# Layer with gated delta heads, latent attention and split-fp32 projections

A Trainium2 kernel in Tile, and a series of changes to it. Each change is traced through the code, then its result is given.

The kernel computes one layer on 768 tokens: a gated delta-rule branch, a latent attention branch, and the projections that join them, with the fp32 operands of the projections split into an F32R high part and low part so that three matmuls make one product. `seven` forms 2 × 2 block products from seven half-width products per step, reading weights from `self.w7` and activations from `self.sx`. Python generators interleave the emission: `mm` adds each matmul's cost to `self.clock`, `run` steps the spawned tasks whose time has come at every yield of the main generator, and a number that a task yields is a pause on that clock. Tile orders reads and writes in the order in which they are emitted, so a task that produces an operand must emit its writes before the main generator emits the matmul that reads them. `here_on` also ties the operations of `combine` behind the last matmul emitted so far.

## The inputs

The reference program's inputs, by name, type and shape:

~~~text
x_prompt: float32 [1, 256, 2048]
x_sample: float32 [1, 512, 2048]
norm_in: float32 [1, 2048]
w_in: float32 [1, 2048, 11360]
conv_w: float32 [1, 5, 3072]
a_log_f: float32 [1, 8]
dt_bias_f: float32 [1, 8]
a_log_b: float32 [1, 8]
dt_bias_b: float32 [1, 8]
o_norm_a: float32 [1, 128]
q_a_norm: float32 [1, 1536]
w_q_b: float32 [1, 1536, 1536]
kv_a_norm: float32 [1, 512]
w_kv_b: float32 [1, 512, 2048]
w_pa: float32 [1, 1024, 2048]
w_pb: float32 [1, 1024, 2048]
w_out: float32 [1, 2048, 2048]
norm_f: float32 [2048]
~~~

## The kernel

This version passes the check below. Parts that the changes do not touch are left out, as marked.

~~~python
from contextlib import ExitStack
import numpy as np
import concourse.bass as bass
import concourse.tile as tile
from concourse import mybir
F32 = mybir.dt.float32
F32R = mybir.dt.float32r
AF = mybir.ActivationFunctionType
ALU = mybir.AluOpType
AX = mybir.AxisListType
PSUM = bass.MemoryType.PSUM
DRAM = bass.MemoryType.DRAM
P = 128
T = 768
NS = 512
D = 2048
KT = D // P
H = 8
NCH = T // P
SEQS = ((0, 1, 2, 3), (4, 5))
EPS = 1e-6
HALVES = ((0, 512), (512, 256))
HT = T // 2
CW = 512
WAIT = 2300.0
STEP = 3000.0
PACE = 48000.0
PAUSE = 1000.0
LAST = 9
OTHERS = range(80, 88)
FIRST = 6
def order():
    conv, lat = list(range(0, 24, 2)), list(range(32, 48, 2))
    silu, rest = [24, 26, 28, 30, 48, 50, 52, 54], list(range(56, OTHERS[0], 2))
    out, between = lat[:FIRST], lat[FIRST:] + silu + rest
    for c in conv:
        out += [c, between.pop(0)]
    return out + between
PAIRS = order()
class Layer:
    def __init__(self, tc, a):
        self.tc, self.nc, self.a = tc, tc.nc, a
        self.es = ExitStack()
        self.lo_turn = 0
        self.clock = 0.0
        self.tasks = []
        self.count = 0
        self.last_pe = None
        self.heads_on = False
        self.nosync = mybir.DependencyInfo(mybir.DependencyClass.NoSync, mybir.DependencyReason.DATA)
    def pin(self, ins, cost):
        if self.last_pe is not None:
            pass
        self.last_pe = ins.ins.name
        self.clock += cost
    def here_on(self, ins):
        self.tc.add_manual_dep(ins.ins, self.last_pe, self.nosync, reason="order")
    def mm(self, out, lhsT, rhs, start, stop, **kw):
        ins = self.nc.tensor.matmul(out, lhsT, rhs, start=start, stop=stop, **kw)
        n, m = rhs.free_size(), lhsT.free_size()
        self.pin(ins, 2.5 + (max(n, 2 * m) if rhs.dtype == F32R else 4 * max(n, m)) / 2.4)
    def tr(self, out, in_, identity):
        self.pin(self.nc.tensor.transpose(out, in_, identity), 110)
    def spawn(self, gen, wait=0.0):
        self.count += 1
        self.tasks.append((self.clock + wait, self.count, gen))
    def step_tasks(self, force=False):
        if not self.tasks:
            return False
        t = min(self.tasks, key=lambda x: x[:2])
        if t[0] > self.clock:
# ... lines 72 to 81 left out
    def run(self, main):
        for want in main:
            while self.step_tasks():
                pass
            if want is not None:
                while not want():
                    assert self.step_tasks(True)
    def pool(self, name, bufs=1, space=None, es=None, side=None):
        kw = {k: v for k, v in (("space", space), ("side", side)) if v is not None}
        if space is None:
            kw["reuse_waits"] = "tile"
        return (es or self.es).enter_context(self.tc.tile_pool(name=name, bufs=bufs, **kw))
    def apsum(self):
        return self.aux.tile([P, 512], F32, name="aps", tag="a")
    def evt(self):
        return self.ev.tile([P, T], F32, name="evt", tag="ev", bufs=3)
    def setup(self):
# ... lines 99 to 101 left out
        cols = c.tile([P, a["cols"].shape[1]], F32, name="cols")
# ... lines 103 to 106 left out
        self.ngin = c.tile([P, KT], F32, name="ngin")
        nc.vector.tensor_scalar(self.ngin, self.gin, -1.0, None, op0=ALU.mult)
        self.eps = c.tile([P, 1], F32, name="eps")
        nc.vector.memset(self.eps, EPS)
        self.oa_d = self.dram.tile([H, P, T], F32, name="oa_d")
        self.sgb_d = self.dram.tile([H, P, T], F32, name="sgb_d")
        self.sma_d = self.dram.tile([16, P, T], F32, name="sma_d")
        self.smb_d = self.dram.tile([16, P, T], F32, name="smb_d")
        self.lat_d = self.dram.tile([16, P, T], F32, name="lat_d")
        self.qkv_d = self.dram.tile([24, P, T], F32, name="qkv_d")
        self.sga_d = self.dram.tile([H, P, T], F32, name="sga_d")
    def setup2(self):
        nc, a = self.nc, self.a
        c = self.gc = self.pool("gc", es=self.les)
        msk = c.tile([P, 5, P], F32, name="msk")
        nc.sync.dma_start(msk, a["consts"][:, 1:])
        self.mUI, self.mLI, self.SL, self.SU, self.ones = (msk[:, i, :] for i in range(5))
        self.minc = (self.mUI, self.mLI)
        mr = c.tile([P, 2, P], F32R, name="mr")
        nc.vector.tensor_copy(mr, msk[:, 2:4, :])
        self.mstrict = (mr[:, 0, :], mr[:, 1, :])
        self.dt = c.tile([P, 2, 16], F32, name="dt")
        nc.sync.dma_start(self.dt, a["dt"].partition_broadcast(P))
    def work_pools(self):
        self.les = ExitStack()
        self.ev = self.pool("ev")
        self.pes = ExitStack()
        self.main = self.pool("main", 2, PSUM, self.pes)
        self.aux = self.pool("aux", 4, PSUM, self.pes)
    SEVEN = ((0, 1, "A11"), (0, 2, "A12"), (1, 0, "S2"), (1, 2, "S3"), (1, 1, "S1"), (1, 3, "A22"), (0, 3, "S4"))
    def weights7(self, src):
        nc = self.nc
        raw = self.wp.tile([P, CW], F32, name="wraw", tag="wraw", bufs=3)
# ... lines 140 to 142 left out
        hi, lo = (self.wp.tile([P, CW], F32R, name=n, tag=n, bufs=3).rearrange("p (b c) -> p b c", b=4) for n in ("whi", "wlo"))
        nc.scalar.copy(hi[:, 1:], raw[:, 1:])
        nc.vector.tensor_tensor(lo[:, 1:], raw[:, 1:], hi[:, 1:].bitcast(F32), op=ALU.subtract)
        thi, tlo = (self.wq.tile([P, 4, P], F32R, name=n, bufs=2) for n in ("Thi", "Tlo"))
        t = self.scratch()
        tt = lambda o, x, y: nc.vector.tensor_tensor(o, x, y, op=ALU.subtract)
        tt(t[:, 1], raw[:, 0], raw[:, 1])
        tt(t[:, 2], raw[:, 3], raw[:, 0])
        tt(t[:, 0], raw[:, 3], t[:, 1])
        tt(t[:, 3], raw[:, 2], t[:, 0])
        nc.scalar.copy(thi, t)
        nc.gpsimd.tensor_tensor(tlo, t, thi.bitcast(F32), op=ALU.subtract)
        return (hi, lo), (thi, tlo)
    def seven(self, done, ahead):
        nc = self.nc
        n = len(self.sx)
        ps = [self.seven_ps.tile([P, 512], F32, name=f"P{i}")[:, :HT] for i in range(7)]
        for j in range(n):
            ahead()
            yield lambda: self.sx[j] is not None
            w = self.w7.pop(0)
            for p, (g, b, x) in zip(ps, self.SEVEN):
                hi, lo = w[g]
                xh, xl = self.sx[j][x]
                for i, (wt, xt) in enumerate(((hi, xh), (lo, xh), (hi, xl))):
                    self.mm(p, wt[:, b], xt, start=(j == 0 and i == 0), stop=(j == n - 1 and i == 2))
                    yield
            if j in self.after:
# ... lines 171 to 175 left out
        s1, s5 = s15[:, 0], s15[:, 1]
        nc.scalar.copy(s1, ps[0])
        add(nc.vector, f11, ps[1], s1)
        add(nc.vector, f12, ps[2], s1)
        add(nc.vector, f22, ps[3], f12)
        nc.scalar.copy(s5, ps[4])
        add(nc.vector, f21, ps[5], f22)
        add(nc.vector, f12, ps[6], f12)
        add(nc.gpsimd, f22, f22, s5)
        add(nc.gpsimd, f12, f12, s5)
        def finish():
            yield 4000
            for i in range(2):
                yield from done[i](f[i])
                yield 1000
        self.spawn(finish())
    def ordinary(self, done, ahead):
        nc = self.nc
        n = KT // 2
        ps = [self.seven_ps.tile([P, 512], F32, name=f"P{i}")[:, :HT] for i in range(4)]
        for j in range(n):
            ahead()
            w = [t.rearrange("p (b c) -> p b c", b=4) for t in self.w7.pop(0)]
            A, B, S = self.sxt[j]
            for k, parts in enumerate(((A, [t[:, 3] for t in S]), tuple([t[:, i] for t in B] for i in range(2)))):
                for t, x in enumerate(parts):
                    for f, b in enumerate(((1, 0), (2, 3))[k]):
                        for i, (l, r) in enumerate(((0, 0), (1, 0), (0, 1))):
                            self.mm(ps[2 * f + t], w[l][:, b], x[r], start=(j == k == i == 0), stop=(j == n - 1 and k == 1 and i == 2))
                        yield
        for i in range(2):
            f = self.sp.tile([P, T], F32, name="xb", bufs=2)
# ... lines 208 to 210 left out
    def combos(self, sp):
        nc, a = self.nc, self.a
        n = KT // 2
        for j in range(n):
            xa, xb = (sp.tile([P, T], F32, name=s, bufs=2) for s in ("xa", "xb"))
# ... lines 216 to 218 left out
            St = sp.tile([P, 2, HT], F32, name="St", bufs=2)
# ... lines 220 to 232 left out
        for j in range(n):
            xa = sp.tile([P, T], F32, name="xa", bufs=2)
# ... lines 235 to 239 left out
    def first_squares(self):
        for i in range(2):
            f = self.feature()[:, :T]
            self.nc.sync.dma_start(f, self.lat_d[i])
            yield 4000
            if i:
                self.nc.scalar.activation(f, f, AF.Square)
                self.nc.gpsimd.tensor_tensor(self.acc, self.acc, f, op=ALU.add)
            else:
                self.nc.scalar.activation(self.acc, f, AF.Square)
    def sums(self):
        nc, a = self.nc, self.a
        r2 = self.tq.tile([P, NCH, 4], F32, name="rcol2")
        for n in range(NCH):
            for i in range(4):
                xt = self.tq.tile([P, 512], F32, name="xtok", bufs=2)
# ... lines 256 to 263 left out
        for c0, m in ((0, 4), (4, 2)):
            bp = self.aux1.tile([P, 512], F32, name="bp")
# ... lines 266 to 272 left out
        self.pad = cv.tile([P, 776], F32, name="pad")
        nc.gpsimd.memset(self.pad, 0.0)
    def phase0(self, pairs):
# ... lines 276 to 281 left out
        two = lambda pool, sh, name: tuple(pool.tile(sh, F32R, name=name + x) for x in "hl")
        A = [two(self.xa, [P, HT], f"A{j}") for j in range(n)]
        B = [two(self.xa, [P, 2, HT], f"B{j}") for j in range(n)]
        S = {j: two(self.xa if j < 2 else sp, [P, 4, HT], f"S{j}") for j in list(range(2)) + list(reversed(range(2, n)))}
# ... lines 286 to 292 left out
        self.scratch = lambda: self.wq.tile([P, 4, P], F32, name="T", bufs=2)
# ... lines 294 to 296 left out
        steps = iter([(i, j) for i, _ in pairs for j in range(n)])
        def prepare():
            for i, j in [next(steps, (None, None))]:
                if i is not None:
                    self.w7.append((self.weights7 if i else self.weights)(a["w_in7"][i][:, j * CW:(j + 1) * CW]))
# ... lines 302 to 309 left out
        def ahead():
            prepare()
            if next(combos, 1) is not None:
                self.startup_done()
        def opened():
            self.startup_done = lambda: None
            ses.close()
            self.rstd = self.const.tile([P, T], F32, name="rstd")
            self.rcol = self.const.tile([P, NCH], F32, name="rcol")
            self.ident = self.const.tile([P, P], F32, name="ident")
            nc.sync.dma_start(self.ident, a["consts"][:, 0, :])
            self.sq = self.pool("sq", es=es)
            self.pair = lambda: self.sq.tile([P, 2, HT], F32, name="s15")
            self.feature = lambda: self.sq.tile([P, 776], F32, name="f", bufs=3)
            self.acc = self.sq.tile([P, T], F32, name="acc")
            self.vcol, self.qcol = (self.const.tile([P, NCH], F32, name=n) for n in ("vcol", "qcol"))
            self.one = self.const.tile([P, 1], F32, name="one")
# ... lines 327 to 349 left out
    def rest_of_x(self, k0, S):
        for k in (k0, k0 + 1):
            raw = self.pad[:, 388 * (k % 2):388 * (k % 2) + HT]
            self.nc.sync.dma_start(raw, self.a["xT"][k][:, HT:])
            hi, lo = (t[:, k % 4] for t in S[k // 4])
            self.halves(hi, lo, raw, self.gin[:, k:k + 1])
            self.C.append((hi, lo))
    def first_weights(self):
        m = 4 * 96
        self.w0 = [self.weights(self.a["w0"][:, c * m:(c + 1) * m], m) for c in range(2)]
    def weights(self, src, n=CW, eng=None):
        nc = self.nc
        raw = self.wp.tile([P, CW], F32, name="wraw", tag="wraw", bufs=3)
        nc.sync.dma_start(raw[:, :n], src)
        hi = self.wp.tile([P, CW], F32R, name="whi", tag="whi", bufs=3)
        lo = self.wp.tile([P, CW], F32R, name="wlo", tag="wlo", bufs=3)
# ... lines 366 to 371 left out
    def project(self, src, nkt, xs, m=P, chunks=None):
        ps = self.main.tile([P, 1024], F32, name="ps", tag="ps")
# ... lines 374 to 383 left out
    def scaled(self, out, ps):
        m = out.shape[0]
        two = lambda t: t.rearrange("p (b c) -> p b c", b=2)
        self.nc.vector.tensor_tensor(two(out), two(ps)[:m, :, :HT], two(self.rstd)[:m], op=ALU.mult)
    def halves(self, dst_h, dst_l, src, g=None, eng=None):
        nc = self.nc
        if g is None:
            nc.scalar.copy(dst_h, src)
            (eng or nc.vector).tensor_tensor(dst_l, src, dst_h.bitcast(F32), op=ALU.subtract)
        else:
            nc.scalar.activation(dst_h, src, AF.Copy, scale=g)
            nc.vector.scalar_tensor_tensor(dst_l, src, g, dst_h.bitcast(F32), op0=ALU.mult, op1=ALU.subtract)
    def three(self, ps, lhs, rhs, ls, rs, start, stop):
        for i, (l, r) in enumerate(((0, 0), (0, 1), (1, 0))):
            self.mm(ps, lhs[l][ls], rhs[r][rs], start=(start and i == 0), stop=(stop and i == 2))
    def parts(self, t):
        return [(o, n, t[0][:, o:o + n], t[1][:, o:o + n]) for o, n in HALVES]
    def rows(self, col, out):
        for c0, m in ((0, 4), (4, 2)):
            ps = self.apsum()
            for n in range(c0, c0 + m):
                self.mm(ps[:, (n - c0) * P:(n - c0 + 1) * P], col[:, n:n + 1].broadcast_to([P, P]), self.ident, start=True, stop=True)
            self.nc.vector.tensor_copy(out[:, c0 * P:(c0 + m) * P], ps[:, :m * P])
    def latent_norm(self, ps, acc, n, col):
        nc, r = self.nc, self.rcol
        for c in range(NCH):
            self.mm(ps[:, c:c + 1], acc[:, c * P:(c + 1) * P], self.one, start=True, stop=True)
        nc.vector.tensor_tensor(col, ps[:, :NCH], r, op=ALU.mult)
        nc.vector.tensor_tensor(col, col, r, op=ALU.mult)
        nc.scalar.activation(col, col, AF.Sqrt, bias=self.eps, scale=1.0 / n)
        nc.vector.reciprocal(col, col)
        nc.vector.tensor_tensor(col, col, r, op=ALU.mult)
    def gates(self, ps):
# ... lines 417 to 419 left out
        self.krope = self.dram.tile([64, T], F32, name="krope")
# ... lines 421 to 426 left out
        e, u, d, r, av = (gt.tile([P, NCH, 16], F32, name="gate" + n) for n in ("e", "u", "d", "r", "a"))
        gcol = c.tile([P, NCH, 16], F32, name="gcol")
        self.bcol = c.tile([P, NCH, 16], F32, name="bcol")
# ... lines 430 to 435 left out
        nc.vector.tensor_scalar(u, e, 1.0, None, op0=ALU.add)
        nc.vector.scalar_tensor_tensor(d, u, -1.0, e, op0=ALU.add, op1=ALU.subtract)
        nc.vector.reciprocal(r, u)
        nc.vector.tensor_tensor(d, d, r, op=ALU.mult)
        nc.scalar.activation(u, u, AF.Ln)
        nc.vector.tensor_tensor(u, u, d, op=ALU.subtract)
        nc.vector.scalar_tensor_tensor(av, av, 0.0, u, op0=ALU.max, op1=ALU.add)
        nc.vector.scalar_tensor_tensor(gcol, av, -1.0, na, op0=ALU.mult, op1=ALU.mult)
        self.ghi = c.tile([P, NCH, 16], F32R, name="ghi")
        self.glo = c.tile([P, NCH, 16], F32R, name="glo")
        nc.vector.tensor_copy(self.ghi, gcol)
        nc.vector.tensor_tensor(self.glo, gcol, self.ghi.bitcast(F32), op=ALU.subtract)
        yield 10000
        cp = self.apsum()
        cv = cp[:, :288].rearrange("p (w n c) -> p w n c", w=6, n=NCH)
        for i, m in enumerate((self.mUI, self.mLI, self.SL, self.SU, self.ones, self.ones)):
            o = (i % 2) * 8
            self.mm(cv[:, i], m, gcol[:, :, o:o + 8], start=True, stop=True)
        ex = c.tile([P, 6, NCH, 8], F32, name="ex")
        nc.scalar.activation(ex, cv, AF.Exp)
        self.eg, self.dec, self.tot = ex[:, 0:2], ex[:, 2:4], ex[:, 4:6]
    def conv(self, ct, f):
# ... lines 458 to 462 left out
        acc = f[:, :772]
        nc.vector.tensor_scalar(acc, pad[:, 0:772], w[:, ct, 0:1], None, op0=ALU.mult)
        for k in range(1, 5):
            yield 1500
            nc.vector.scalar_tensor_tensor(acc, pad[:, k:k + 772], w[:, ct, k:k + 1], acc, op0=ALU.mult, op1=ALU.add)
        nc.scalar.activation(acc, acc, AF.Silu)
        nc.sync.dma_start(self.qkv_d[ct][:, 0:NS], f[:, 0:NS])
        nc.sync.dma_start(self.qkv_d[ct][:, NS:T], f[:, NS + 4:T + 4])
    def gdn_setup(self):
        nc, gp = self.nc, self.gp
        self.X = [gp.tile([P, NCH, P], F32, name=f"X{d}") for d in range(2)]
        self.W = [gp.tile([P, NCH, 64], F32, name=f"W{d}") for d in range(2)]
        for t in self.X + self.W:
            nc.gpsimd.memset(t, 0.0)
        self.V = gp.tile([P, 32, 32], F32, name="V")
    def gdn(self):
        nc, gp, heads, last = self.nc, self.gp, self.heads, -PACE
        for h in range(H):
            heads.append(dict(h=h, prev=heads[-1] if h else None, merged=0, left=4))
        self.spawn(self.gdn_ahead())
        for h, s in enumerate(heads):
            while h > 1 and not heads[h - 2].get("chained"):
                yield 500
            kq = s["kq"] = gp.tile([P, 2, T], F32, name="kq", bufs=2)
            for i, t in enumerate((8 + h, h)):
                nc.sync.dma_start(kq[:, i, :], self.qkv_d[t])
            yield 4000
            while not s.get("decayed") or self.clock < last + PACE or (h and not heads[h - 1].get("placed")):
                yield 500
            last = self.clock
# ... lines 493 to 496 left out
    def gdn_ahead(self):
        for h, s in enumerate(self.heads):
            while h > 2 and not self.heads[h - 3].get("done"):
                yield 500
            yield from self.gdn_decays(s)
    def gdn_inverse(self, s):
        gp = self.gp
        R = yield from self.gdn_blocks(s)
        while s["prev"] and not s["prev"].get("chained"):
            yield 300
        self.gdn_place(s, R)
        s["placed"] = True
        s["q1s"] = gp.tile([P, NCH, 32], F32, name="q1s")
        s["q2s"] = gp.tile([P, NCH, 64], F32, name="q2s")
# ... lines 511 to 513 left out
    def tposed(self, src):
        out = []
        for c0, n in ((0, 4), (4, 2)):
            ps = self.apsum()
            for i in range(n):
                self.tr(ps[:, i * P:(i + 1) * P], src[:, (c0 + i) * P:(c0 + i + 1) * P], self.ident)
            out.append((c0, n, ps[:, :n * P].rearrange("p (n c) -> p n c", c=P)))
        return out
    def gdn_decays(self, s):
        nc, gp, h = self.nc, self.gp, s["h"]
        E = s["E"] = gp.tile([P, 2, NCH, P], F32, name="E", bufs=3)
        for d in range(2):
            mask = self.minc[d].unsqueeze(1).broadcast_to([P, 3, P])
            for g0 in (0, 3):
                parts = []
                for src in (self.ghi, self.glo):
                    rh = gp.tile([P, 3, P], F32R, name="rh", tag="rh", bufs=3)
# ... lines 531 to 541 left out
    def gdn_front(self, s):
        nc, gp, h, kq = self.nc, self.gp, s["h"], s["kq"]
        small = lambda name, sh: gp.tile([P] + sh, F32, name=name, bufs=2)
        kT = kq[:, 0, :]
        ss = s["ss"] = small("ss", [2, NCH])
        ktok = s["ktok"] = gp.tile([P, NCH, P], F32, name="ktok", bufs=2)
# ... lines 548 to 560 left out
        E = s["E"]
        U = s["U"] = gp.tile([P, 2, NCH, P], F32, name="U", bufs=2)
        for n0 in range(0, NCH, 2):
# ... lines 564 to 570 left out
            qk = gp.tile([P, 3, P], F32, name="qk", tag="rh", bufs=3)[:, 0:2]
# ... lines 572 to 575 left out
    def gdn_values(self, s):
        nc, gp = self.nc, self.gp
        small = lambda name, sh: gp.tile([P] + sh, F32, name=name, bufs=2)
# ... lines 579 to 586 left out
        vT = gp.tile([P, T], F32, name="vT")
# ... lines 588 to 591 left out
        vs = s["vs"] = gp.tile([P, NCH, P], F32, name="vs")
# ... lines 593 to 595 left out
    def gdn_blocks(self, s):
        nc, gp = self.nc, self.gp
        U, X, W, V = s["U"], self.X, self.W, self.V
        Y = gp.tile([P, 16, 32], F32, name="Y")
        nc.sync.dma_start(Y, self.a["eye_rows"])
        PK = gp.tile([P, 32, 32], F32, name="PK")
# ... lines 602 to 610 left out
        spare = gp.tile([P, 2, 16, 32], F32, name="spare", tag="PK")
# ... lines 612 to 634 left out
    def gdn_merge(self, s, d):
# ... lines 636 to 641 left out
        for p in range(2):
            A, B = src(p), dst(p)
            for n in range(NCH):
                self.mm(q1[B, 32 * n:32 * n + 32], U[A, n, B], W[A, n, wc], start=True, stop=True, tile_position=(A.start, B.start))
        for p in range(2):
            B = dst(p)
# ... lines 648 to 650 left out
        for p in range(2):
            A, B = src(p), dst(p)
# ... lines 653 to 656 left out
        for p in range(2):
            A, B = src(p), dst(p)
# ... lines 659 to 662 left out
        A, B = slice(64 * d, 64 * d + 64), slice(64 * (1 - d), 64 * (1 - d) + 64)
# ... lines 664 to 678 left out
    def gdn_chain(self, s, q, d):
        nc, gp, h, o = self.nc, self.gp, s["h"], s["E"][:, d]
        chunks = SEQS[q] if d == 0 else SEQS[q][::-1]
        S = None
        for step, n in enumerate(chunks):
# ... lines 684 to 687 left out
            else:
# ... lines 689 to 691 left out
                r = gp.tile([P, P], F32, name=f"r{q}{d}", tag=f"r{q}{d}")
                nc.vector.scalar_tensor_tensor(r, p1[:, 0:P], self.eg[:, d, n, h:h + 1], s["vs"][:, n, :], op0=ALU.mult, op1=ALU.subtract)
                t = gp.tile([P, P], F32, name=f"t{q}{d}", tag=f"t{q}{d}")
# ... lines 695 to 698 left out
            vn = gp.tile([P, P], F32, name=f"vn{q}{d}", tag=f"r{q}{d}")
            nc.vector.tensor_scalar(vn, p2[:, 0:P], s["cc" if first else "ncc"][:, d, n:n + 1], None, op0=ALU.mult)
            if not last:
                kd = gp.tile([P, P], F32, name=f"kd{q}{d}", tag=f"t1{d}" if q else f"kd0{d}")
# ... lines 703 to 708 left out
            if not last:
                new = gp.tile([P, P], F32, name=f"S{q}{d}", bufs=2 - q)
# ... lines 711 to 714 left out
                S = new
# ... lines 716 to 724 left out
    def gdn_end(self, s):
# ... lines 726 to 728 left out
        rq = gp.tile([P, NCH], F32, name="rqs", bufs=2)
        nc.vector.tensor_scalar(rq, s["rq"], float(P) ** -0.5, None, op0=ALU.mult)
        so = gp.tile([P, NCH], F32, name="so", bufs=2)
        junk = gp.tile([P, P], F32, name="junk", tag="t00")
# ... lines 733 to 735 left out
        f = gp.tile([P, NCH], F32, name="f", bufs=2)
# ... lines 737 to 739 left out
        sga = gp.tile([P, T], F32, name="sga", tag="vT")
# ... lines 741 to 747 left out
    def done(self, t):
# ... lines 749 to 751 left out
        def plain(f):
# ... lines 753 to 765 left out
            if t in (43, 47):
# ... lines 767 to 769 left out
                ps = self.aux1.tile([P, 512], F32, name="bp")
# ... lines 771 to 789 left out
    def park(self, i):
        return self.lp.tile([P, T], F32R, name=f"L{i}", tag=f"L{i}")
# ... lines 792 to 800 left out
        def gdn(ps):
            yield from self.gates(ps)
            self.ges.close()
            self.gp = self.pool("gp", es=self.ges)
            self.gdn_setup()
            self.heads_on = True
            yield from self.gdn()
# ... lines 808 to 815 left out
    def rotary(self, src):
        nc = self.nc
        sw = self.evt()
        for b in range(0, P, 64):
            nc.sync.dma_start(sw[b:b + 32], src[b + 32:b + 64])
            nc.sync.dma_start(sw[b + 32:b + 64], src[b:b + 32])
        nc.gpsimd.tensor_tensor(sw, sw, self.sin, op=ALU.mult)
        nc.vector.tensor_tensor(src, src, self.cos, op=ALU.mult)
        nc.vector.tensor_tensor(src, src, sw, op=ALU.add)
    def phase2(self):
# ... lines 826 to 831 left out
        drams = lambda name, n, sh: [self.dram.tile(sh, F32, name=f"{name}{i}") for i in range(n)]
        self.kn_d, self.qn_d = drams("kn_d", H, [P, T]), drams("qn_d", H, [P, T])
        self.v_d, self.qr_d = drams("v_d", H, [P, NCH, P]), drams("qr_d", 4, [P, T])
        self.kr_d = self.dram.tile([P, T], F32, name="kr_d")
        def kv():
            yield from self.latents(range(12, 16), self.gkv, lambda i: (self.park(2 * i - 24), self.park(2 * i - 23)))
            self.rows(self.vcol, self.rstd)
            self.kvn = True
        def q():
            yield from self.latents(range(12), self.gq, lambda i: tuple(cp.tile([P, T], F32R, name=f"c{x}{i}") for x in "hl"))
            while not self.kdone:
                yield 500
            self.rows(self.qcol, self.rstd)
            self.qn = True
# ... lines 846 to 849 left out
        def out(ps, row, dst):
            t = self.evt()
            nc.vector.tensor_tensor(t, ps[:, :T], row, op=ALU.mult)
            nc.sync.dma_start(dst, t)
# ... lines 854 to 859 left out
        for j in range(4):
            acc = [self.main.tile([P, 1024], F32, name="ps", tag="ps"), self.apsum()]
# ... lines 862 to 877 left out
        nc.sync.dma_start(self.sin, a["sin"])
        kr = self.evt()
        nc.sync.dma_start(kr[0:64], self.krope)
        nc.sync.dma_start(kr[64:128], self.krope)
# ... lines 882 to 885 left out
        for j in range(4):
            ps = yield from self.project(a["w_qr"][j], 12, xs)
            raw = self.evt()
            nc.vector.tensor_tensor(raw, ps[:, :T], self.rstd, op=ALU.mult)
            self.rotary(raw)
            nc.sync.dma_start(self.qr_d[j], raw)
        for h in range(H):
            ps = yield from self.project(a["w_qn"][h], 12, xs)
# ... lines 894 to 896 left out
            if h == 6:
                yield lambda: len(self.heads) == H and all(s.get("done") for s in self.heads)
                self.heads_on = False
                self.ges.close()
                self.les.close()
# ... lines 902 to 905 left out
    def load(self, to, i, src, place, name):
        raw = self.evt()
        self.nc.sync.dma_start(raw, src)
        if place is None:
            t = tuple(self.ap.tile([P, T], F32R, name=name + x) for x in "hl")
        else:
            t = (self.park(place), self.park(place + 1))
        self.halves(t[0], t[1], raw, eng=self.nc.gpsimd)
        to[i] = t
    def early(self):
        self.ob_d = self.dram.tile([H, P, T], F32, name="ob_d")
        self.q, self.k, self.qpe = {}, {}, {}
        for to, i, src, place, name in ((self.k, -1, self.kr_d, 0, "kpe"), (self.q, 0, self.qn_d[0], 2, "qn"),
                                        (self.k, 0, self.kn_d[0], 4, "kn")):
            self.load(to, i, src, place, name)
            yield 4000
        self.load_rotary(0)
    def load_rotary(self, h):
        nc, raw, q = self.nc, self.evt(), self.park(6 + h % 2)
        for i in range(2):
            nc.sync.dma_start(raw[64 * i:64 * i + 64], self.qr_d[h // 2][64 * (h % 2):64 * (h % 2) + 64])
        nc.scalar.copy(q, raw)
        nc.gpsimd.tensor_tensor(q[64:], raw[64:], q[64:].bitcast(F32), op=ALU.subtract)
        self.qpe[h] = q
    def attention(self):
        nc, a = self.nc, self.a
        ap = self.ap
        sc = float(192) ** -0.5
        q, k, v, qpe, ob = self.q, self.k, {}, self.qpe, {}
        kpe = k[-1]
        def loads(h):
            self.load(q, h, self.qn_d[h], 2 if h % 2 == 0 else None, "qn")
            yield 3000
            self.load(k, h, self.kn_d[h], 4 if h % 2 == 0 else None, "kn")
            yield 3000
            self.load_rotary(h)
        def two(name, sh, bufs):
            return tuple(ap.tile(sh, F32R, name=name + x, bufs=bufs) for x in "hl")
        units = [(h, t0, n, b0) for h in range(H) for t0, n, b0 in ((0, 512, 0), (0, 512, 2), (512, 256, 0))]
        full = slice(0, P)
        def scores(u):
            h, t0, n, b0 = u["u"]
            keys = slice(t0, t0 + n)
            u["pr"] = []
            for i in range(2):
                qs = slice(t0 + (b0 + i) * P, t0 + (b0 + i + 1) * P)
                s = self.apsum()[:, :n]
                self.three(s, q[h], k[h], (full, qs), (full, keys), True, False)
                self.mm(s, qpe[h][:, qs], kpe[0][:, keys], start=False, stop=False)
                self.mm(s, qpe[h][:64, qs], kpe[1][:64, keys], start=False, stop=True)
                m = ap.tile([P, 1], F32, name="m", bufs=4)
                nc.vector.reduce_max(m, s, axis=AX.X)
                nc.vector.tensor_scalar(m, m, -sc, None, op0=ALU.mult)
                pr = ap.tile([P, 512], F32, name="pr", bufs=6)
                z = ap.tile([P, 1], F32, name="z", bufs=4)
                nc.scalar.activation(pr[:, :n], s, AF.Exp, bias=m, scale=sc, accum_out=z)
                nc.vector.reciprocal(z, z)
                if i:
                    nc.vector.tensor_scalar(pr[:, :n], pr[:, :n], z, None, op0=ALU.mult)
                else:
                    nc.scalar.mul(pr[:, :n], pr[:, :n], z)
                u["pr"].append(pr)
                yield PAUSE
        def transposes(u):
            h, t0, n, b0 = u["u"]
            u["p"] = two("pt", [P, 4, 256], 2)
            for i, pr in enumerate(u["pr"]):
                pt = self.apsum()
                for c in range(n // P):
                    self.tr(pt[:, c * P:(c + 1) * P], pr[:, c * P:(c + 1) * P], self.ident)
                hi, lo = (t[:, :n // P, i * P:(i + 1) * P] for t in u["p"])
                self.halves(hi, lo, pt[:, :n].rearrange("p (c q) -> p c q", q=P))
                yield PAUSE
        def product(u):
            h, t0, n, b0 = u["u"]
            po = self.apsum()
            for c in range(n // P):
                for i, (l, r) in enumerate(((0, 0), (0, 1), (1, 0))):
                    self.mm(po[:, :256], v[h][l][:, t0 // P + c, :], u["p"][r][:, c, :], start=(c == 0 and i == 0), stop=(c == n // P - 1 and i == 2))
            w = slice(t0 + b0 * P, t0 + b0 * P + 256)
            nc.vector.tensor_tensor(ob[h][:, w], po[:, :256], ob[h][:, w], op=ALU.mult)
            if t0:
                nc.sync.dma_start(self.ob_d[h], ob.pop(h))
            yield PAUSE
        us = [dict(u=u) for u in units]
        for t in range(len(us) + 3):
            if t < len(us):
                h = t // 3
                if t % 3 == 0 and h + 1 < H:
                    self.spawn(loads(h + 1))
                if t % 3 == 1:
                    raw = ap.tile([P, NCH, P], F32, name="rawv")
                    nc.sync.dma_start(raw, self.v_d[h])
                    v[h] = two("v", [P, NCH, P], 2)
                    self.halves(v[h][0], v[h][1], raw, eng=nc.gpsimd)
                    ob[h] = ap.tile([P, T], F32, name="ob", bufs=2)
                    nc.sync.dma_start(ob[h], self.sgb_d[h])
                while not (h in q and h in k and h in qpe):
                    yield 300
                yield from scores(us[t])
            if 0 <= t - 2 < len(us):
# ... lines 1007 to 1012 left out
    def load_halves(self, src, es, name, side=None):
        pool = self.pool(name, es=es, side=side)
        out = []
        for h in range(H):
            raw = self.evt()
            self.nc.sync.dma_start(raw, src[h])
            hi = pool.tile([P, T], F32R, name=f"{name}h{h}")
            lo = pool.tile([P, T], F32R, name=f"{name}l{h}")
            self.halves(hi, lo, raw)
            out.append(self.parts((hi, lo)))
        return out
    def phase3(self):
        nc, a = self.nc, self.a
        pa_d = self.dram.tile([16, P, T], F32, name="pa_d")
        self.aes, bes, tes = ExitStack(), ExitStack(), ExitStack()
        self.ap = self.pool("ap", es=self.aes, side="right")
        self.attended = False
        self.spawn(self.attention())
        tp = self.pool("tp", es=self.oes)
        for f in range(16):
            g = tp.tile([P, T], F32, name="g", bufs=2)
# ... lines 1034 to 1037 left out
            if f == LAST:
                yield lambda: self.attended
                op = self.pool("ob", es=bes, side="right")
                ob, hx = [self.operands(op, h) for h in range(4)], [None] * 4
                tp2 = self.pool("tp2", es=tes, side="right")
                def heads():
                    yield 6000
                    for h, t in enumerate(ob):
                        raw = [tp2.tile([P, T], F32, name=n, bufs=2) for n in ("g", "pa")]
                        for i in range(2):
                            self.here_on(nc.sync.dma_start(raw[i], self.ob_d[h + 4 * i]))
                        yield 1000
                        yield from self.combine(raw, *t)
                        hx[h] = self.places(*t)
                self.spawn(heads())
                self.scratch = lambda: tp2.tile([P, 4, P], F32, name="T", bufs=2)
                prepare = self.preparer([(a["w_pb7"][j], i) for j in range(8) for i in range(4)])
        prepare()
        prepare()
        self.oes.close()
        self.pes.close()
        ses = ExitStack()
        self.seven_ps = self.pool("p7", 1, PSUM, ses)
        self.feature = self.evt
        self.pair = lambda: tp2.tile([P, 2, HT], F32, name="s15")
        self.after = {}
        self.sx = hx
        mx = self.pool("mx")
        m, raws, sx = [None] * 8, [], [None] * 8
        m_d = self.dram.tile([8, P, HT], F32, name="m_d")
        def mixed(j, i, g, pa):
            def done(f):
                x = raws[j][i]
                nc.vector.tensor_tensor(g, f, g, op=ALU.mult)
                nc.vector.tensor_tensor(x, g, pa, op=ALU.add)
                if i == 0:
                    nc.sync.dma_start(m_d[j], x[:, HT:])
                elif j < 2:
                    yield 2000
                    yield from here(j)
                return
                yield
            return done
        def here(j):
            h = j - 2
            lo = [mx.tile([P, T], F32R, name=f"mX{i}{j}", tag=f"R{i}{j - 1}") for i in range(2)]
            if j < 2:
                hi = [mx.tile([P, T], F32R, name=f"mH{i}{j}") for i in range(2)]
            else:
                hi = [op.tile([P, T], F32R, name=f"mH{i}{j}", tag=f"X{i}{h}" if h < 4 else f"H{i}{h - 4}") for i in range(2)]
            m[j] = lo, hi, (mx if j < 2 else op if h < 4 else np_).tile([P, 2, 3, HT], F32R, name=f"mS{j}", tag=f"S{h}")
            yield from self.combine(raws[j], *m[j])
            sx[j] = self.places(*m[j])
        for j in range(8):
            raws.append([mx.tile([P, T], F32, name=f"R{i}{j}") if j < 7 else op.tile([P, T], F32, name=f"R{i}7", tag=f"H{i}2") for i in range(2)])
            tiles = [tp2.tile([P, T], F32, name=n, bufs=2) for n in ("g", "pa") * 2]
            srcs = [d[f] for f in (j, j + 8) for d in (self.smb_d, pa_d)]
            loads = iter(zip(tiles, srcs))
            def ahead(n=iter(range(4))):
                prepare()
                for _ in range((0, 1, 1, 2)[next(n)]):
                    nc.sync.dma_start(*next(loads))
            if j == 7:
                self.after = {h: (lambda h=h: self.spawn(here(h + 2))) for h in range(2)}
            yield from self.seven([mixed(j, i, *tiles[2 * i:2 * i + 2]) for i in range(2)], ahead)
        prepare = self.preparer([(a["w_out7"][j], i) for j in range(7) for i in range(8)])
        prepare()
        prepare()
        while self.tasks:
            self.step_tasks(True)
        tes.close()
        np_ = self.pool("np", es=tes, side="right")
        turn = iter(range(99))
        self.scratch = lambda: op.tile([P, 4, P], F32, name="T", tag=f"H{next(turn) % 2}3")
        self.after = {h: (lambda p=p: self.spawn(here(p))) for h, p in ((0, 5), (2, 6), (4, 7))}
        self.spawn(here(4))
        y_d = self.dram.tile([14, P, T], F32, name="y_d")
        acc = self.rstd
        self.pair = lambda: np_.tile([P, 2, HT], F32, name="s15")
        def added(f, xs):
            def done(t):
# ... lines 1119 to 1122 left out
                else:
                    nc.scalar.activation(x, t, AF.Square)
                    nc.gpsimd.tensor_tensor(acc, acc, x, op=ALU.add)
                nc.scalar.activation(t, t, AF.Copy, scale=self.nf[:, f:f + 1])
                nc.sync.dma_start(y_d[f], t)
# ... lines 1128 to 1131 left out
        def last_weights(c, hi, lo):
            raw = self.wp.tile([P, CW], F32, name="wraw", tag="wraw", bufs=3)
            nc.sync.dma_start(raw, a["w_out"][:, c * CW:(c + 1) * CW])
            self.halves(hi, lo, raw)
            ws[c] = hi, lo
        def freed(j):
            if j < 2:
                old = mx.tile([P, 4, CW], F32R, name=f"old{j}", tag=f"S{j - 2}")
                for i in range(2):
                    last_weights(2 * j + i, old[:, 2 * i], old[:, 2 * i + 1])
            else:
                old_y(op, j, 3)
        def old_y(pool, j, n):
            t = pool.tile([P, n, T], F32, name=f"yT{j}", tag=f"S{j - 2}")
            f = 3 * (j - 2)
            nc.sync.dma_start(t, y_d[f:f + n].rearrange("f p t -> p f t"))
            yT.append((f, n, t))
        for j in range(7):
            xs = []
            def ahead(n=iter(range(8))):
                prepare()
                for i in [next(n) - 6]:
                    if i >= 0:
                        xs.append(op.tile([P, T], F32, name=f"x{i}", tag=f"H{i}2"))
                        nc.sync.dma_start(xs[i], a["xT"][2 * j + i])
# ... lines 1157 to 1164 left out
        for c in range(6, 8):
            last_weights(c, *(self.wq.tile([P, CW], F32R, name=n, bufs=2) for n in ("Thi", "Tlo")))
# ... lines 1167 to 1170 left out
        yp = np_.tile([P, 9, 2 * P], F32, name="yp", tag="S5")
        out = self.pool("out", 8, PSUM)
        bank = lambda: out.tile([P, 512], F32, name="ops", tag="o")
# ... lines 1174 to 1176 left out
        def rest_of_m():
            rs = []
            for j in range(10):
                if j < 8:
                    raw = self.evt()[:, :HT]
                    nc.sync.dma_start(raw, m_d[j])
                    rs.append(raw)
                if j > 1:
                    self.halves(m[j - 2][1][0][:, HT:], m[j - 2][0][0][:, HT:], rs[j - 2])
                yield 1400
# ... lines 1187 to 1209 left out
        for n in range(NCH):
            w = slice(n * P, n * P + P)
            y = yp[:, 4 + n % 4]
            nc.sync.dma_start(y, a["x"][w, g0:])
            ps = bank()[:, :2 * P]
            for k in range(KT):
                self.three(ps, halves[k], ws[k // 2], (full, w), (full, slice((k % 2) * 256, (k % 2) * 256 + 256)), k == 0, k == KT - 1)
                yield
            self.spawn(end(n, ps, y), 2600 if n < 1 else 300)
        while self.tasks:
            self.step_tasks(True)
        tes.close()
        bes.close()
    def preparer(self, steps):
        steps = iter(steps)
        def prepare():
            for src, i in [next(steps, (None, 0))]:
                if src is not None:
                    self.w7.append(self.weights7(src[:, i * CW:(i + 1) * CW]))
        return prepare
    def operands(self, pool, j):
        X, Hi = ([pool.tile([P, T], F32R, name=f"{n}{i}{j}") for i in range(2)] for n in "XH")
        return X, Hi, pool.tile([P, 2, 3, HT], F32R, name=f"S{j}")
    def places(self, X, Hi, S):
        two = lambda i, o: (Hi[i][:, o:o + HT], X[i][:, o:o + HT])
        d = {"A11": two(0, 0), "S3": two(0, HT), "A12": two(1, 0), "A22": two(1, HT)}
        d.update({n: (S[:, 0, i], S[:, 1, i]) for i, n in enumerate(("S1", "S2", "S4"))})
        return d
    def combine(self, raw, X, Hi, S):
        nc = self.nc
        xa, xb = raw
        t = self.evt().rearrange("p (b c) -> p b c", b=2)
        a11, a21, a12, a22 = xa[:, :HT], xa[:, HT:], xb[:, :HT], xb[:, HT:]
        tt = lambda eng, o, x, y, op=ALU.subtract: self.here_on(eng.tensor_tensor(o, x, y, op=op))
        copy = lambda o, x: self.here_on(nc.scalar.copy(o, x))
        tt(nc.vector, t[:, 0], a21, a22, ALU.add)
        tt(nc.vector, t[:, 1], t[:, 0], a11)
        copy(Hi[1], xb)
        tt(nc.gpsimd, a21, a11, a21)
        yield 1800
        copy(S[:, 0, :2], t)
        tt(nc.gpsimd, X[1], xb, Hi[1].bitcast(F32))
        yield 1800
        tt(nc.vector, S[:, 1, :2], t, S[:, 0, :2].bitcast(F32))
        copy(Hi[0], xa)
        tt(nc.vector, a12, a12, t[:, 1])
        yield 1800
        tt(nc.vector, X[0], xa, Hi[0].bitcast(F32))
        copy(S[:, 0, 2], a12)
        tt(nc.vector, S[:, 1, 2], a12, S[:, 0, 2].bitcast(F32))
    def whole(self):
        yield from self.phase1()
        yield from self.phase2()
        yield from self.phase3()
    def emit(self):
        with self.es:
            self.setup()
            self.run(self.whole())
            assert not self.tasks
def tiles(w, m):
    k, n = w.shape
    return np.ascontiguousarray(w.reshape(k // P, P, n // m, m).transpose(2, 1, 0, 3).reshape(n // m, P, (k // P) * m))
def cols(v):
    return np.ascontiguousarray(v.reshape(-1, P).T)
def sevens(wt, pairs):
    n = wt.shape[2] // (2 * P)
    q = wt.reshape(-1, P, 2, n, P)
    q = np.stack([q[list(p)] for p in pairs])
    return np.ascontiguousarray(np.stack([q[:, 1, :, 0], q[:, 0, :, 0], q[:, 0, :, 1], q[:, 1, :, 1]], axis=3)).reshape(len(pairs), P, n * 512)
# ... lines 1279 to 1316 left out
def kernel(**inputs):
# ... lines 1318 to 1322 left out
    for name, v in arrays.items():
        a[name] = nc.dram_tensor("in_" + name, v.shape, mybir.dt.from_np(v.dtype), kind="ExternalInput").ap()
    a["y"] = nc.dram_tensor("out_y", (T, 2 * P), F32, kind="ExternalOutput").ap()
    a["yT"] = nc.dram_tensor("out_yT", (14, P, T), F32, kind="ExternalOutput").ap()
# ... lines 1327 to 1333 left out
~~~

## The check

Each version is built for the chip and then run in the instruction-level simulator with its race detector on. The run must end, and the outputs must be finite and agree with the reference within bounds. A version can fail by a data race (a PSUM bank conflict among them), a semaphore race, a deadlock, NaN or inf, wrong values, a read of memory that it has not written, or a refusal by the build. The simulator fills memory that was never written with NaN and refuses most reads of bytes that still belong to an earlier tile. Tile gives a tile its slot at its first write; tiles of one tag take their slots in the order in which the code first writes them, while other ready work may be reordered; a deadlock over slots is found when the kernel is built.

## Change 1, to the kernel above

~~~diff
--- before.py
+++ after.py
@@ -1052,8 +1052,8 @@
                 self.spawn(heads())
                 self.scratch = lambda: tp2.tile([P, 4, P], F32, name="T", bufs=2)
                 prepare = self.preparer([(a["w_pb7"][j], i) for j in range(8) for i in range(4)])
-        prepare()
-        prepare()
+                prepare()
+                prepare()
         self.oes.close()
         self.pes.close()
         ses = ExitStack()
@@ -1061,7 +1061,7 @@
         self.feature = self.evt
         self.pair = lambda: tp2.tile([P, 2, HT], F32, name="s15")
         self.after = {}
-        self.sx = hx
+        self.sx = [self.places(*t) for t in ob]
         mx = self.pool("mx")
         m, raws, sx = [None] * 8, [], [None] * 8
         m_d = self.dram.tile([8, P, HT], F32, name="m_d")
~~~

The change moves the two `prepare()` calls into the `f == LAST` branch and fills `self.sx` with the places of all four `ob` entries at once. Two things are to be checked: whether `heads()` has emitted every `combine` write to `ob[j]` before `seven` emits its matmuls on `self.sx[j]`, and whether the remaining projections still get `whi` and `wlo` slots while two prepared weights hold theirs.

Six passes, `f` = 10 to 15, follow the branch at `LAST = 9`. A projection over eight heads, with three products each across 768 columns, adds 24 × 325 = 7800 to `self.clock`, so 46800 pass before `seven` starts. `heads()` pauses 6000 and then four times 1000 + 3 × 1800, together 31600. Even if it could resume only every 975, a whole k-tile, the sum would be 38025. With `self.sx` filled at once, `yield lambda: self.sx[j] is not None` holds nothing back, yet the last write to `ob[3]` is emitted 8775 or more ahead of step 0.

`whi` and `wlo` have `bufs=3`, `Thi` and `Tlo` have `bufs=2`. Two prepared weights keep two slots of each until steps 0 and 1 of `seven`. One `whi` and one `wlo` slot remain. A projection's weight tile there is released by that projection's own matmuls, which read no prepared tile and no bank of `seven_ps`; the next weight tile then takes the slot. No projection waits on `seven`, so no circle closes.

Verdict: it passes the check.

Result: the version passed the check.

## Change 2, on top of change 1

~~~diff
--- before.py
+++ after.py
@@ -463,7 +463,7 @@
         acc = f[:, :772]
         nc.vector.tensor_scalar(acc, pad[:, 0:772], w[:, ct, 0:1], None, op0=ALU.mult)
         for k in range(1, 5):
-            yield 1500
+            yield 2000
             nc.vector.scalar_tensor_tensor(acc, pad[:, k:k + 772], w[:, ct, k:k + 1], acc, op0=ALU.mult, op1=ALU.add)
         nc.scalar.activation(acc, acc, AF.Silu)
         nc.sync.dma_start(self.qkv_d[ct][:, 0:NS], f[:, 0:NS])
@@ -916,17 +916,9 @@
         self.ob_d = self.dram.tile([H, P, T], F32, name="ob_d")
         self.q, self.k, self.qpe = {}, {}, {}
         for to, i, src, place, name in ((self.k, -1, self.kr_d, 0, "kpe"), (self.q, 0, self.qn_d[0], 2, "qn"),
-                                        (self.k, 0, self.kn_d[0], 4, "kn")):
+                                        (self.k, 0, self.kn_d[0], 4, "kn"), (self.qpe, 0, self.qr_d[0], 6, "qpe")):
             self.load(to, i, src, place, name)
             yield 4000
-        self.load_rotary(0)
-    def load_rotary(self, h):
-        nc, raw, q = self.nc, self.evt(), self.park(6 + h % 2)
-        for i in range(2):
-            nc.sync.dma_start(raw[64 * i:64 * i + 64], self.qr_d[h // 2][64 * (h % 2):64 * (h % 2) + 64])
-        nc.scalar.copy(q, raw)
-        nc.gpsimd.tensor_tensor(q[64:], raw[64:], q[64:].bitcast(F32), op=ALU.subtract)
-        self.qpe[h] = q
     def attention(self):
         nc, a = self.nc, self.a
         ap = self.ap
@@ -938,21 +930,21 @@
             yield 3000
             self.load(k, h, self.kn_d[h], 4 if h % 2 == 0 else None, "kn")
             yield 3000
-            self.load_rotary(h)
+            if h % 2 == 0:
+                self.load(qpe, h // 2, self.qr_d[h // 2], 6 if h % 4 == 0 else None, "qpe")
         def two(name, sh, bufs):
             return tuple(ap.tile(sh, F32R, name=name + x, bufs=bufs) for x in "hl")
         units = [(h, t0, n, b0) for h in range(H) for t0, n, b0 in ((0, 512, 0), (0, 512, 2), (512, 256, 0))]
         full = slice(0, P)
         def scores(u):
             h, t0, n, b0 = u["u"]
-            keys = slice(t0, t0 + n)
+            rows, keys = slice(64 * (h % 2), 64 * (h % 2) + 64), slice(t0, t0 + n)
             u["pr"] = []
             for i in range(2):
                 qs = slice(t0 + (b0 + i) * P, t0 + (b0 + i + 1) * P)
                 s = self.apsum()[:, :n]
                 self.three(s, q[h], k[h], (full, qs), (full, keys), True, False)
-                self.mm(s, qpe[h][:, qs], kpe[0][:, keys], start=False, stop=False)
-                self.mm(s, qpe[h][:64, qs], kpe[1][:64, keys], start=False, stop=True)
+                self.three(s, qpe[h // 2], kpe, (rows, qs), (rows, keys), False, True)
                 m = ap.tile([P, 1], F32, name="m", bufs=4)
                 nc.vector.reduce_max(m, s, axis=AX.X)
                 nc.vector.tensor_scalar(m, m, -sc, None, op0=ALU.mult)
@@ -1000,7 +992,7 @@
                     self.halves(v[h][0], v[h][1], raw, eng=nc.gpsimd)
                     ob[h] = ap.tile([P, T], F32, name="ob", bufs=2)
                     nc.sync.dma_start(ob[h], self.sgb_d[h])
-                while not (h in q and h in k and h in qpe):
+                while not (h in q and h in k and h // 2 in qpe):
                     yield 300
                 yield from scores(us[t])
             if 0 <= t - 2 < len(us):
@@ -1038,7 +1030,7 @@
             if f == LAST:
                 yield lambda: self.attended
                 op = self.pool("ob", es=bes, side="right")
-                ob, hx = [self.operands(op, h) for h in range(4)], [None] * 4
+                ob = [self.operands(op, h) for h in range(4)]
                 tp2 = self.pool("tp2", es=tes, side="right")
                 def heads():
                     yield 6000
@@ -1046,9 +1038,8 @@
                         raw = [tp2.tile([P, T], F32, name=n, bufs=2) for n in ("g", "pa")]
                         for i in range(2):
                             self.here_on(nc.sync.dma_start(raw[i], self.ob_d[h + 4 * i]))
-                        yield 1000
+                        yield 2000
                         yield from self.combine(raw, *t)
-                        hx[h] = self.places(*t)
                 self.spawn(heads())
                 self.scratch = lambda: tp2.tile([P, 4, P], F32, name="T", bufs=2)
                 prepare = self.preparer([(a["w_pb7"][j], i) for j in range(8) for i in range(4)])
@@ -1086,8 +1077,8 @@
             else:
                 hi = [op.tile([P, T], F32R, name=f"mH{i}{j}", tag=f"X{i}{h}" if h < 4 else f"H{i}{h - 4}") for i in range(2)]
             m[j] = lo, hi, (mx if j < 2 else op if h < 4 else np_).tile([P, 2, 3, HT], F32R, name=f"mS{j}", tag=f"S{h}")
-            yield from self.combine(raws[j], *m[j])
             sx[j] = self.places(*m[j])
+            return self.combine(raws[j], *m[j])
         for j in range(8):
             raws.append([mx.tile([P, T], F32, name=f"R{i}{j}") if j < 7 else op.tile([P, T], F32, name=f"R{i}7", tag=f"H{i}2") for i in range(2)])
             tiles = [tp2.tile([P, T], F32, name=n, bufs=2) for n in ("g", "pa") * 2]
@@ -1246,14 +1237,14 @@
         tt(nc.vector, t[:, 1], t[:, 0], a11)
         copy(Hi[1], xb)
         tt(nc.gpsimd, a21, a11, a21)
-        yield 1800
+        yield 2000
         copy(S[:, 0, :2], t)
         tt(nc.gpsimd, X[1], xb, Hi[1].bitcast(F32))
-        yield 1800
+        yield 2000
         tt(nc.vector, S[:, 1, :2], t, S[:, 0, :2].bitcast(F32))
         copy(Hi[0], xa)
         tt(nc.vector, a12, a12, t[:, 1])
-        yield 1800
+        yield 2000
         tt(nc.vector, X[0], xa, Hi[0].bitcast(F32))
         copy(S[:, 0, 2], a12)
         tt(nc.vector, S[:, 1, 2], a12, S[:, 0, 2].bitcast(F32))
~~~

The change loads rotary queries per head pair, has `here` set `sx[j]` and return the `combine` generator, and sets several pauses to 2000. Two things are to be checked: whether each `qpe` pair stays intact in its slots until both heads' `scores` have read matching `rows`, and whether `here(7)`'s `combine` emits its last writes before `seven` reads `sx[7]`.

`early` loads pair 0 into `park(6)` and `park(7)`. Pair 2 takes the same tags, `L6` and `L7`; pairs 1 and 3 share the `ap` tiles `qpeh` and `qpel`. `loads(4)` is spawned at `t` = 9, after head 1's last `scores` at `t` = 5, and `loads(6)` at `t` = 15, after head 3's last at `t` = 11. Every read of an old pair is emitted before the write that replaces it. `kr[0:64]` and `kr[64:128]` both receive `self.krope`, and `qr_d[h // 2]` keeps head `h` in rows from `64 * (h % 2)`, so `rows` pairs the right operands.

A step of `seven` is 21 matmuls of 162.5, or 3412.5. `here(7)` sets `sx[7]` when it is called after step 4, so only the pauses order its `combine`. Each pause of 2000 ends at the 13th matmul, 2112.5 on; three make 6337.5. Steps 5 and 6 take 6825, so the last write, `S[:, 1, 2]`, is emitted 487.5 before step 7. `here(4)` to `here(6)` have three steps or more, and the earlier ones are drained by `while self.tasks` ahead of the `w_out7` passes.

`heads()` now pauses 6000 and then sixteen times 2000. Even if these ended only on whole k-tiles of 975, they would be 6825 and 2925 long, and the four `ob` entries would be complete at 18525, 30225, 41925 and 53625. Steps 0 to 3 of the first `seven` start at 46800, 50212.5, 53625 and 57037.5, so each entry is written ahead of its step.

Verdict: it passes the check.

Result: the version passed the check.

## Change 3, to the kernel above

~~~diff
--- before.py
+++ after.py
@@ -1086,8 +1086,8 @@
             else:
                 hi = [op.tile([P, T], F32R, name=f"mH{i}{j}", tag=f"X{i}{h}" if h < 4 else f"H{i}{h - 4}") for i in range(2)]
             m[j] = lo, hi, (mx if j < 2 else op if h < 4 else np_).tile([P, 2, 3, HT], F32R, name=f"mS{j}", tag=f"S{h}")
-            yield from self.combine(raws[j], *m[j])
             sx[j] = self.places(*m[j])
+            return self.combine(raws[j], *m[j])
         for j in range(8):
             raws.append([mx.tile([P, T], F32, name=f"R{i}{j}") if j < 7 else op.tile([P, T], F32, name=f"R{i}7", tag=f"H{i}2") for i in range(2)])
             tiles = [tp2.tile([P, T], F32, name=n, bufs=2) for n in ("g", "pa") * 2]
@@ -1246,14 +1246,14 @@
         tt(nc.vector, t[:, 1], t[:, 0], a11)
         copy(Hi[1], xb)
         tt(nc.gpsimd, a21, a11, a21)
-        yield 1800
+        yield 3200
         copy(S[:, 0, :2], t)
         tt(nc.gpsimd, X[1], xb, Hi[1].bitcast(F32))
-        yield 1800
+        yield 3200
         tt(nc.vector, S[:, 1, :2], t, S[:, 0, :2].bitcast(F32))
         copy(Hi[0], xa)
         tt(nc.vector, a12, a12, t[:, 1])
-        yield 1800
+        yield 3200
         tt(nc.vector, X[0], xa, Hi[0].bitcast(F32))
         copy(S[:, 0, 2], a12)
         tt(nc.vector, S[:, 1, 2], a12, S[:, 0, 2].bitcast(F32))
~~~

The change makes `here` set `sx[j]` before returning the `combine` generator, and lengthens the three pauses in `combine` from 1800 to 3200. Two things are to be checked: whether the `combine` started after step 4 for `here(7)` emits all its writes before `seven` reads `sx[7]`, and whether those for `here(4)` to `here(6)` likewise finish ahead of the matmuls on `sx[4]` to `sx[6]`.

`mm` charges 2.5 + 384 / 2.4 = 162.5 per matmul, so a step of 21 in `seven` takes 3412.5. `here` now holds no `yield`: the call after step 4 sets `sx[7]` and returns, and `yield lambda: self.sx[j] is not None` passes at once. Its `combine` starts with step 5 and resumes no earlier than 3200, 6400 and 9600 later, while step 7 opens at 6825. The first product there is `A11`, `Hi[0]` with `X[0]`. `copy(Hi[0], xa)` was emitted at the second resume, at 6500. The third matmul, emitted at 7150, reads `X[0]`, which is written only after the third pause. That tile is `mX07`, tag `R06`: the slot still belongs to `raws[6][0]`.

`here(4)` and `here(5)` have four steps, 13650, and `here(6)` has three, 10237.5, against 3 × 3250 = 9750. Those finish in time. Step 7 multiplies stale bytes, which would spoil the sums on a chip too.

Verdict: it reads memory that it has not written, or goes out of bounds.

Result: the version read memory that it had not written, or went out of bounds.

~~~text
RuntimeError: Attempt to read data for sbuf tensor mX07_25195 (id: 3945) accessed memory that's potentially conflicting with
  - R06_24555 (line 1092, 
~~~

## Change 4, on top of change 2

~~~diff
--- before.py
+++ after.py
@@ -463,7 +463,7 @@
         acc = f[:, :772]
         nc.vector.tensor_scalar(acc, pad[:, 0:772], w[:, ct, 0:1], None, op0=ALU.mult)
         for k in range(1, 5):
-            yield 2000
+            yield 2600
             nc.vector.scalar_tensor_tensor(acc, pad[:, k:k + 772], w[:, ct, k:k + 1], acc, op0=ALU.mult, op1=ALU.add)
         nc.scalar.activation(acc, acc, AF.Silu)
         nc.sync.dma_start(self.qkv_d[ct][:, 0:NS], f[:, 0:NS])
@@ -1038,7 +1038,7 @@
                         raw = [tp2.tile([P, T], F32, name=n, bufs=2) for n in ("g", "pa")]
                         for i in range(2):
                             self.here_on(nc.sync.dma_start(raw[i], self.ob_d[h + 4 * i]))
-                        yield 2000
+                        yield 2600
                         yield from self.combine(raw, *t)
                 self.spawn(heads())
                 self.scratch = lambda: tp2.tile([P, 4, P], F32, name="T", bufs=2)
@@ -1237,14 +1237,14 @@
         tt(nc.vector, t[:, 1], t[:, 0], a11)
         copy(Hi[1], xb)
         tt(nc.gpsimd, a21, a11, a21)
-        yield 2000
+        yield 2600
         copy(S[:, 0, :2], t)
         tt(nc.gpsimd, X[1], xb, Hi[1].bitcast(F32))
-        yield 2000
+        yield 2600
         tt(nc.vector, S[:, 1, :2], t, S[:, 0, :2].bitcast(F32))
         copy(Hi[0], xa)
         tt(nc.vector, a12, a12, t[:, 1])
-        yield 2000
+        yield 2600
         tt(nc.vector, X[0], xa, Hi[0].bitcast(F32))
         copy(S[:, 0, 2], a12)
         tt(nc.vector, S[:, 1, 2], a12, S[:, 0, 2].bitcast(F32))
~~~

The change lengthens the pauses in `conv`, `heads()` and `combine` from 2000 to 2600. Two things are to be checked: whether `heads()` emits every `combine` write to `ob[j]` before the first `seven` pass reads `self.sx[j]`, and whether the `combine` spawned through `self.after` for `here(7)` emits its writes to `m[7]` before `seven` reaches `sx[7]`.

`heads()` pauses 6000, then 2600 + 3 × 2600 = 10400 for each of four entries, 47600 in all. Six projections, `f` = 10 to 15, at 24 × 325 = 7800 each, put step 0 of `seven` at 46800 and steps 1 to 3 at 50212.5, 53625 and 57037.5. If the pauses ended only on whole k-tiles of 975, they would be 6825 and 2925 long: `ob[2]` would be complete at 41925 and `ob[3]` at 53625. Each entry is written ahead of its step.

`here(7)` is called after step 4 and sets `sx[7]` there, so the wait in `seven` lets step 7 through. A matmul costs 162.5, and 2600 is exactly 16 of them: `combine` resumes 2600, 5200 and 7800 after its start. Steps 5 and 6 last 6825. In step 7, `A11` reads `Hi[0]`, written at 5200, in two matmuls, and the third, emitted at 7150, reads `X[0]`. That is `mX07`, whose write comes at 7800. Its tag is `R06`, so the matmul reads bytes that still belong to `raws[6][0]`.

Verdict: it reads memory that it has not written, or goes out of bounds.

Result: the version read memory that it had not written, or went out of bounds.

~~~text
RuntimeError: Attempt to read data for sbuf tensor mX07_25219 (id: 3941) accessed memory that's potentially conflicting with
  - R06_24579 (line 1083, 
~~~

## Change 5, on top of change 2

~~~diff
--- before.py
+++ after.py
@@ -24,9 +24,9 @@
 CW = 512
 WAIT = 2300.0
 STEP = 3000.0
-PACE = 48000.0
+PACE = 46000.0
 PAUSE = 1000.0
-LAST = 9
+LAST = 12
 OTHERS = range(80, 88)
 FIRST = 6
 def order():
@@ -159,7 +159,6 @@
         ps = [self.seven_ps.tile([P, 512], F32, name=f"P{i}")[:, :HT] for i in range(7)]
         for j in range(n):
             ahead()
-            yield lambda: self.sx[j] is not None
             w = self.w7.pop(0)
             for p, (g, b, x) in zip(ps, self.SEVEN):
                 hi, lo = w[g]
@@ -463,7 +462,7 @@
         acc = f[:, :772]
         nc.vector.tensor_scalar(acc, pad[:, 0:772], w[:, ct, 0:1], None, op0=ALU.mult)
         for k in range(1, 5):
-            yield 2000
+            yield 3200
             nc.vector.scalar_tensor_tensor(acc, pad[:, k:k + 772], w[:, ct, k:k + 1], acc, op0=ALU.mult, op1=ALU.add)
         nc.scalar.activation(acc, acc, AF.Silu)
         nc.sync.dma_start(self.qkv_d[ct][:, 0:NS], f[:, 0:NS])
@@ -1038,7 +1037,7 @@
                         raw = [tp2.tile([P, T], F32, name=n, bufs=2) for n in ("g", "pa")]
                         for i in range(2):
                             self.here_on(nc.sync.dma_start(raw[i], self.ob_d[h + 4 * i]))
-                        yield 2000
+                        yield 3200
                         yield from self.combine(raw, *t)
                 self.spawn(heads())
                 self.scratch = lambda: tp2.tile([P, 4, P], F32, name="T", bufs=2)
@@ -1237,14 +1236,14 @@
         tt(nc.vector, t[:, 1], t[:, 0], a11)
         copy(Hi[1], xb)
         tt(nc.gpsimd, a21, a11, a21)
-        yield 2000
+        yield 3200
         copy(S[:, 0, :2], t)
         tt(nc.gpsimd, X[1], xb, Hi[1].bitcast(F32))
-        yield 2000
+        yield 3200
         tt(nc.vector, S[:, 1, :2], t, S[:, 0, :2].bitcast(F32))
         copy(Hi[0], xa)
         tt(nc.vector, a12, a12, t[:, 1])
-        yield 2000
+        yield 3200
         tt(nc.vector, X[0], xa, Hi[0].bitcast(F32))
         copy(S[:, 0, 2], a12)
         tt(nc.vector, S[:, 1, 2], a12, S[:, 0, 2].bitcast(F32))
~~~

The change sets `LAST` to 12 and `PACE` to 46000, removes the `self.sx[j]` wait from `seven`, and lengthens the pauses in `conv`, `heads()` and `combine` to 3200. Two things are to be checked: whether the projections left after `f == LAST` cover `heads()` so that `ob[j]` is written before `seven` reads it, and whether `here(7)`'s `combine` finishes before `seven` reads `sx[7]`.

Three passes, `f` = 13 to 15, follow the branch at `LAST = 12`. At 24 × 325 = 7800 per projection over eight heads, step 0 of `seven` starts 23400 after `self.spawn(heads())`, and step 1, another 21 × 162.5 later, at 26812.5. `heads()` pauses 6000, then 3200 + 3 × 3200 = 12800 per entry, so `ob[0]` is complete at 18800, or at 22425 if the pauses ended only on whole k-tiles of 975, before step 0. For `ob[1]` the first three segments of `combine` come no earlier than 22000, 25200 and 28400. `copy(Hi[0], xa)` stands in the third. Step 1 opens with `A11`, whose high part is `Hi[0]` of `ob[1]`, the tile `H01`. That matmul is emitted at 26812.5, `seven` waits for nothing before it, and the write comes 1587.5 or more later, so `H01` is read with no write behind it.

`here(7)` is a second fault: 3 × 3200 = 9600 against 6825 for steps 5 and 6, so `X[0]` of `m[7]` is late for `sx[7]`. The `w_pb7` passes precede the `w_out7` passes, so `H01` is met first.

Verdict: it reads memory that it has not written, or goes out of bounds.

Result: the version read memory that it had not written, or went out of bounds.

~~~text
RuntimeError: Attempt to read data for sbuf tensor H01_23160 (id: 3547) accessed memory that's potentially conflicting with
  - vl_22788 (line 935, 
~~~
